# A change to a kernel

A Trainium2 kernel in raw Bass. Each change is traced through the code before it is run; then its result is given, and at the end why.

## The inputs

From the reference program:

~~~python
D_MODEL = 1024
BATCH = 1
SEQ = 512
DEPTH = 1
DEC_BATCH = 8
DEC_SEQ = 1
PAST_LEN = 1024
PAGE_SIZE = 128
H_RET = 8
HD_RET = D_MODEL // 16
RET_CHUNK = 128
RET_THETA = 10000.0
H_NSA = 8
G_NSA = 2
R_NSA = H_NSA // G_NSA
HD_NSA = D_MODEL // 16
CMP_BLK = 64
N_SEL = 16
WINDOW = 512
WIN_QBLK = 128
SEL_QCH = 32
SEL_FORCE = 1.0e4
ROPE_THETA = 500000.0
ROPE_DIMS = HD_NSA // 4
N_MEM = 256
H_MEM = 4
HD_MEM = D_MODEL // 8
PEER_KEYS = 128
PEER_HEADS = 8
PEER_DKEY = 128
PEER_TOPK = 16
PEER_CHUNK = 256
N_EXPERTS = PEER_KEYS * PEER_KEYS
EPS = 1e-6
D_RET = H_RET * HD_RET
D_NSA = H_NSA * HD_NSA
D_MIX = D_RET + D_NSA
D_KV = G_NSA * HD_NSA
D_IN = 4 * D_RET + D_NSA + 6 * D_KV + 3 * H_NSA
kernel_name = 'hymba_retnet_nsa_peer_step'
~~~

The reference program's inputs, by name, type and shape:

~~~text
x_prompt: float32 [1, 512, 1024]
x_sample: float32 [8, 1, 1024]
mem_prompt: float32 [1, 256, 1024]
state_ret: float32 [1, 8, 8, 64, 64]
cache_cmp_k: float32 [1, 80, 2, 128, 64]
cache_cmp_v: float32 [1, 80, 2, 128, 64]
cache_slc_k: float32 [1, 80, 2, 128, 64]
cache_slc_v: float32 [1, 80, 2, 128, 64]
cache_win_k: float32 [1, 8, 2, 512, 64]
cache_win_v: float32 [1, 8, 2, 512, 64]
cache_mem_k: float32 [1, 8, 256, 4, 128]
cache_mem_v: float32 [1, 8, 256, 4, 128]
page_table: int32 [8, 8]
norm_mix_g: float32 [1, 1024]
w_in: float32 [1, 1024, 3352]
ret_gn_g: float32 [1, 512]
cmp_w: float32 [1, 2, 64, 64, 64]
cmp_b: float32 [1, 2, 64]
w_out: float32 [1, 1024, 1024]
norm_mem_g: float32 [1, 1024]
mem_norm_g: float32 [1, 1024]
w_mq: float32 [1, 1024, 512]
w_mk: float32 [1, 1024, 512]
w_mv: float32 [1, 1024, 512]
w_mo: float32 [1, 512, 1024]
norm_ffn_g: float32 [1, 1024]
peer_wq: float32 [1, 1024, 1024]
peer_subkeys: float32 [1, 8, 2, 128, 64]
peer_u: float32 [1, 16384, 1024]
peer_v: float32 [1, 16384, 1024]
norm_final_g: float32 [1024]
~~~

## The kernel

This version passes the check below. Parts that the changes do not touch are left out, as marked.

~~~python
from contextlib import ExitStack
import concourse.bass as bass
from concourse import mybir
ALU = mybir.AluOpType
ACT = mybir.ActivationFunctionType
AX = mybir.AxisListType
F32 = mybir.dt.float32
U32 = mybir.dt.uint32
P = 128
D = 1024
KC = D // P
SEQ = 512
PT = SEQ // P
DB = 8
NT = PT + 1
SAMPLE = PT
H = 8
HD = 64
G = 2
R4 = H // G
CMP = 64
PAST = 1024
PAGES = PAST // P
BG = DB * G
NMEM = 256
HM = 4
HDM = 128
NKEY = 128
TOPK = 16
SLOTS = H * TOPK
D_IN = 4 * 512 + 512 + 6 * P + 3 * H
C_RQ, C_RK, C_RV, C_RG, C_NQ, C_CK, C_CV, C_SK, C_SV, C_WK, C_WV, C_NG = (
    0, 512, 1024, 1536, 2048, 2560, 2688, 2816, 2944, 3072, 3200, 3328)
CHUNKS = [(c, min(512, D_IN - c)) for c in range(0, D_IN, 512)]
EPS = 1e-6
NEG = -1.0e30
RING = 8
TURNS = SLOTS // RING
# ... lines 39 to 44 stand in the diff
STEP_TURNS = ((1, 1), (2, 2), (3, 3), (4, 4), (5, 5), (6, 8), (7, 13), (8, 15), (9, 19), (10, 20), (11, 23),
              (12, 24), (13, 25), (14, 26), (15, 31), (16, 34), (17, 35), (18, 38), (19, 40), (20, 41), (21, 42),
              (22, 43), (23, 44), (24, 45), (25, 50), (26, 51), (27, 52), (28, 57), (29, 58), (30, 61), (31, 69),
              (32, 70))
STEPS_DONE = 99
GELU_A = 0.044715
GELU_B = 0.7978845608028654
def rows_of(t):
    return P if t < PT else DB
class Arena:
    def __init__(self, tensor, at, end):
        self.tensor, self.at, self.end = tensor, at, end
    def take(self, *shape):
        n = 1
        for s in shape:
            n *= s
        a = self.at
        self.at += n
        assert self.at <= self.end, (self.at, self.end)
        v = self.tensor[:, a:a + n]
        names = "abcd"[:len(shape)]
        if len(shape) > 1:
            v = v.rearrange(f"p ({' '.join(names)}) -> p {' '.join(names)}", **dict(zip(names, shape)))
        return v
    def part(self, off, size):
        return Arena(self.tensor, self.at + off, self.at + off + size)
def trunk_kernel(nc, a, c, out):
    with ExitStack() as ctx:
        def sb(name, shape, dt=F32):
            return ctx.enter_context(nc.sbuf_tensor(name, shape, dt))
        def sem(name):
            return ctx.enter_context(nc.semaphore(name))
# ... lines 77 to 81 left out
        sc_cv = scratch("sc_cv", (BG, HD))
        sc_cat = scratch("sc_cat", (2, DB, 512))
        sc_hn = scratch("sc_hn", (DB, D))
        words = 51900
        arena = sb("arena", [P, words])
        base = Arena(arena, 0, words)
        h = base.take(NT, D)
        gain = base.take(3, D)
# ... lines 90 to 101 left out
        cmp_neg = base.take(PT, H)
        own_neg = base.take(256)
        group = base.take(64)
        blk_excl = base.take(16)
        blk_rank = base.take(16)
        page_f = base.take(10)
        row_add = base.take(3)
        iota16 = base.take(16)
        eye8 = base.take(DB, DB)
        mean_sq = base.take(16)
        rstd = base.take(16)
        gn_v = base.take(H)
        gn_r = base.take(H)
        neg_max = base.take(16)
        exp_sum = base.take(2, H)
        gate = base.take(3 * H)
        gate_w = base.take(H)
        drop_neg = base.take(16)
        c_kT = base.take(272)
        c_v = base.take(2, HD)
        col = base.take(160)
        blk_idx = sb("blk_idx", [P, 2], U32)
        row_idx = sb("row_idx", [P, BG], U32)
        page_i = sb("page_i", [P, 10], mybir.dt.int32)
        x0 = base.at
        XW = words - x0
        proj = [base.part(t * D_IN, D_IN).take(D_IN) for t in range(NT)]
        cat = base.part(NT * D_IN, NT * D).take(NT, D)
        r2 = NT * D_IN + NT * D
        MIXC = 512 + P + H * P + NT * 128 + NT * 16 + 512
        R2W = XW - r2 - MIXC
        ar = base.part(XW - MIXC, MIXC)
        gn_gain = ar.take(512)
        tri = ar.take(P)
        decay = ar.take(H, P)
        rot_ret = ar.take(NT, 2, 2, 32)
        rot_nsa = ar.take(NT, 2, 8)
        c_vblk = ar.take(512)
        ar = base.part(r2, R2W)
# ... lines 141 to 150 stand in the diff
        rqT = ar.take(H, P)
        rkT = ar.take(H, P)
        nqT = ar.take(H, P)
        kT = ar.take(2, G, SEQ)
        att = ar.take(H, P)
        probs = ar.take(3, SEQ)
        probsT = ar.take(2, SEQ)
# ... lines 158 to 164 stand in the diff
        cpT = ar.take(P)
        W_BANK, RING_AT, AREA2 = 0, KC * D, 2 * KC * D
        AREA2W = r2 - 2 * D - AREA2
        ar = base.part(r2, XW - r2)
        hn3 = ar.take(NT, D)
        s_all = ar.take(2, H * 256)
        s_held = hn3[:, 3:NT, :].rearrange("p t n -> p (t n)")
        skT = ar.take(H, 256)
        mv = ar.take(2, 512)
        mkT = ar.take(HM, NMEM)
        act_p = ar.take(SLOTS)
        act_part = ar.take(16)
        diag = ar.take(len(PE_SLOTS), P)
# ... lines 178 to 200 left out
        ring = base.part(RING_AT, RING * D).take(RING, D)
        hn_s = base.part(W_BANK, DB * D).take(DB, D)
        ar = base.part(W_BANK, BG * 512)
        key_rows = ar.take(BG, 512)
        val_rows = key_rows
        ar = base.part(W_BANK, BG * 512)
        win_keys = ar.take(BG, 256)
        win_vals = ar.take(BG, 256)
        ar = base.part(W_BANK, BG * 512)
        s_state = ar.take(HD, HD)
        s_prod = ar.take(HD, HD)
        ar = base.part(AREA2, AREA2W)
        q_mask = ar.take(BG, 64)
        own_q = ar.take(BG, 64)
        keyT = ar.take(2, 512)
        cmp_p = ar.take(256)
        ar = base.part(AREA1, AREA1W)
# ... lines 218 to 225 left out
        ar = base.part(W_BANK, KC * D)
        w_mk = ar.take(KC, 512)
        w_mv = ar.take(KC, 512)
# ... lines 229 to 231 left out
        ar = base.part(AREA1, AREA1W)
        mT = ar.take(KC, NMEM)
        mk = ar.take(2, 512)
        ar = base.part(W_BANK, KC * D)
        w_mq2 = ar.take(KC, 512)
        w_mo = ar.take(HM, D)
        w_mq1 = base.part(RING_AT, KC * 512).take(KC, 512)
        mem_piece = base.part(W_BANK, 4 * D).take(4, D)
# ... lines 240 to 245 left out
        front.w_out = front.wq = base.part(RING_AT, KC * D).take(KC, D)
        back.w_out = back.wq = base.part(W_BANK, KC * D).take(KC, D)
        front.w_mq, back.w_mq = w_mq1, w_mq2
        front.hnT = base.part(AREA1, AREA1W).take(KC, front.width)
        catT2 = s_all[:, 1, :].rearrange("p (b k r) -> p b k r", b=2, k=KC)
        front.catT = {t: catT2[:, t % 2] for t in front.tiles}
        ar = base.part(NT * D_IN, 3 * D)
        front.qT_m = ar.take(HM, front.width)
        front.oT_m = ar.take(HM, front.width)
        front.qT_p = base.part(NT * D_IN, 3 * D).take(H, front.width)
        probs_at = s_all[:, 0, :].rearrange("p (x b n) -> p x b n", x=4, b=2)
        front.m_probs, front.m_probsT = probs_at[:, 0], probs_at[:, 1]
        ar = base.part(AREA1, AREA1W)
        back.hnT = ar.take(KC, back.width)
        back.catT = {t: back.hnT[:, :, back.at[t]:back.at[t] + rows_of(t)] for t in back.tiles}
# ... lines 261 to 263 left out
        back.m_probs = ar.take(2, NMEM)
        back.m_probsT = ar.take(2, NMEM)
        ar = base.part(AREA2, AREA2W)
        qm_mask = ar.take(32, 32)
        own_m = ar.take(32, 32)
        mkT_s = ar.take(2, 512)
        ms_probs = ar.take(NMEM)
        ms_probsT = ar.take(2, 32)
        x_in = sem("x_in")
        consts_in = sem("consts_in")
        eps_set = sem("eps_set")
        mean_ready = sem("mean_ready")
        std_ready = sem("std_ready")
# ... lines 277 to 282 stand in the diff
        rotated = sem("rotated")
        rows_stored = sem("rows_stored")
        idx_ready = sem("idx_ready")
        blk_in = [sem("blk_even"), sem("blk_odd")]
        own_blk_in = sem("own_blk_in")
        cmpw_in = sem("cmpw_in")
        blkT_done = sem("blkT_done")
        blkT_ready = sem("blkT_ready")
        cmp_done = sem("cmp_done")
        cmp_ready = sem("cmp_ready")
        vblk_in = sem("vblk_in")
        vblk_zero = sem("vblk_zero")
        headT_done = sem("headT_done")
        headT_ready = sem("headT_ready")
        att_done = sem("att_done")
        att_ready = sem("att_ready")
        vz_ready = sem("vz_ready")
        ret_done = sem("ret_done")
        state_ready = sem("state_ready")
        cs_done = sem("cs_done")
        cs_ready = sem("cs_ready")
# ... lines 304 to 413 left out
        const_loads = [
# ... lines 415 to 417 left out
            (cmp_vis, c["cmp_vis"]), (cmp_neg, c["cmp_neg"]), (rot_ret, c["rot_ret"]), (rot_nsa, c["rot_nsa"]),
# ... lines 419 to 430 left out
        def advance(steps, last):
            while upcoming.setdefault(steps, 0) <= last:
                upcoming[steps] = next(steps)
        upcoming = {}
        block = ctx.enter_context(nc.Block())
        @block.sync
        def _(sp):
            for t in range(NT):
                src = a["x_prompt"][0, t * P:(t + 1) * P, :] if t < PT else a["x_sample"][:, 0, :]
                sp.dma_start(h[0:rows_of(t), t, :], src).then_inc(x_in, 16)
            for i, name in enumerate(("norm_mix_g", "norm_mem_g", "norm_ffn_g")):
                sp.dma_start(gain[:, i, :], a[name].partition_broadcast(P)).then_inc(consts_in, 16)
            for dst, src in const_loads:
# ... lines 444 to 449 stand in the diff
            for t in range(NT):
                sp.wait_ge(rotated, t + 1)
                R = rows_of(t)
                if t < PT:
                    for name, c0 in (("p_cmp_k", C_CK), ("p_cmp_v", C_CV), ("p_slc_k", C_SK), ("p_slc_v", C_SV)):
                        sp.dma_start(out[name][0, 0, t].rearrange("g k d -> k g d"),
                                     proj[t][:, c0:c0 + P].rearrange("p (g d) -> p g d", g=G)
                                     ).then_inc(rows_stored, 16)
                    for name, c0 in (("p_win_k", C_WK), ("p_win_v", C_WV)):
                        sp.dma_start(out[name][0, 0, :, t * P:(t + 1) * P].rearrange("g k d -> k g d"),
                                     proj[t][:, c0:c0 + P].rearrange("p (g d) -> p g d", g=G)
                                     ).then_inc(rows_stored, 16)
                else:
                    for name, c0 in (("s_cmp_k", C_CK), ("s_cmp_v", C_CV), ("s_slc_k", C_SK), ("s_slc_v", C_SV)):
                        sp.dma_start(out[name][0].rearrange("b g x d -> b (g x d)"),
                                     proj[t][0:R, c0:c0 + P]).then_inc(rows_stored, 16)
                    for name, c0 in (("s_win_k", C_WK), ("s_win_v", C_WV)):
                        sp.dma_start(out[name][0, :, :, 511, :], proj[t][0:R, c0:c0 + P].rearrange(
                            "p (g d) -> p g d", g=G)).then_inc(rows_stored, 16)
                    sp.dma_start(sc_heads.rearrange("x b n -> b x n"), proj[t][0:R, 0:5 * 512].rearrange(
                        "p (x n) -> p x n", x=5)).then_inc(rows_stored, 16)
                    sp.dma_start(sc_gates, proj[t][0:R, C_NG:C_NG + 3 * H]).then_inc(rows_stored, 16)
# ... lines 472 to 486 stand in the diff
            sp.dma_start(sc_cv, cv_out[0:BG, :]).then_inc(scratch_stored, 16)
            sp.wait_ge(scratch_stored, 16)
            sp.wait_ge(vblk_zero, 1)
            cvr = sc_cv.rearrange("(n g k) d -> g n k d", g=G, k=2)
            for hh in range(H):
                sp.dma_start(c_vblk[hh * 8:hh * 8 + 8, hh * HD:(hh + 1) * HD], cvr[hh // R4]).then_inc(vblk_in, 16)
            sp.wait_ge(state_ready, PT)
            sp.dma_start(out["p_state"][0, 0].rearrange("h d e -> d h e"), state[0:HD, :, :]).then_inc(state_stored, 16)
            sp.wait_ge(cat_ready, PT)
            sp.wait_ge(state_stored, 16)
            for t in range(2):
                sp.dma_start(mem_x[:, t, :], a["mem_prompt"][0, t * P:(t + 1) * P, :]).then_inc(mem_in, 16)
            sp.dma_start(memn_gain, a["mem_norm_g"].partition_broadcast(P)).then_inc(mem_in, 16)
            w_out = a["w_out"].rearrange("(k p) n -> p k n", p=P)
            sp.dma_start(front.w_out, w_out).then_inc(w_out_in, 16)
# ... lines 502 to 523 left out
            for i, name in ((S_SK, "s_slc_k"), (S_SV, "s_slc_v")):
                src = out[name][0].rearrange("b g x d -> (b g) x d")
                sp.dma_start(s_rows[0:64, i, :], src.broadcast_to((BG, R4, HD))).then_inc(s_rows_in, 16)
            for i, name in ((S_WK, "s_win_k"), (S_WV, "s_win_v")):
                src = out[name][0].rearrange("b g k d -> (b g) k d")[:, 511:512, :]
                sp.dma_start(s_rows[0:64, i, :], src.broadcast_to((BG, R4, HD))).then_inc(s_rows_in, 16)
# ... lines 530 to 543 left out
            sp.dma_start(cat[0:DB, SAMPLE, :].rearrange("p (x n) -> p x n", x=2),
# ... lines 545 to 548 left out
            sp.wait_ge(out_done, 2 * NT)
            sp.dma_start(back.w_mq, w_mq).then_inc(mq_in, 16)
            sp.dma_start(w_mo, w_mo_rows).then_inc(mo_in, 16)
            for piece, (s, v) in enumerate(((qm_done, 2 * HM), (m_keyT_done, DB), (m_keyT_done, 2 * DB),
# ... lines 553 to 557 left out
            sp.wait_ge(mo_done, 2 * NT)
            sp.dma_start(back.wq, wq).then_inc(wq_in, 16)
            sp.wait_ge(hn_ready, 3 * NT + 2)
            sp.dma_start(sc_hn, hn3[0:DB, SAMPLE, :]).then_inc(scratch_stored, 16)
            sp.wait_ge(scratch_stored, 64)
            sp.wait_ge(qp_done, 2 * H)
            sp.dma_start(hn_s.rearrange("p b d -> p (b d)"), sc_hn.rearrange("b d -> (b d)").partition_broadcast(P)).then_inc(hns_in, 16)
            for t in range(NT):
                R = rows_of(t)
                sp.wait_ge(y_ready, t + 1)
                dst = out["y_prompt"][0, t * P:(t + 1) * P, :] if t < PT else out["y_sample"][:, 0, :]
                sp.dma_start(dst, hn3[0:R, t, :]).then_inc(y_stored, 16)
            sp.wait_ge(rows_stored, ROWS_STORED)
            sp.wait_ge(state_stored, 16)
            sp.wait_ge(s_stored, 16)
            sp.wait_ge(scratch_stored, 64)
            sp.wait_ge(y_stored, 16 * (2 + 4 + NT))
# ... lines 575 to 587 stand in the diff
                    ).then_inc(blk_in[n % 2], 16)
            def gather_pages(dst, name, s):
                src = a[name][0].rearrange("n g (q j) d -> (n g q) (j d)", q=16)
                for bg in range(BG):
                    pool.indirect_dma_start(
                        out=dst[:, bg, :], out_offset=None, in_=src,
                        in_offset=bass.IndirectOffsetOnAxis(ap=row_idx[:, bg:bg + 1], axis=0)).then_inc(s, 16)
            pool.wait_ge(mo_done, 2 * len(front.tiles))
            gather_pages(key_rows, "cache_slc_k", key_in[0])
            def gather(name, idx, k):
                pool.indirect_dma_start(
                    out=ring[:, k, :], out_offset=None, in_=a[name][0],
                    in_offset=bass.IndirectOffsetOnAxis(ap=idx, axis=0)).then_inc(row_in[k], 16)
# ... lines 601 to 622 left out
            for t in range(PT):
                for table, name in enumerate(("peer_u", "peer_v")):
                    if t == 0 and table == 0:
                        continue
# ... lines 627 to 631 left out
            pool.wait_ge(routed, H * NT + 1)
            for x, name in enumerate(("peer_u", "peer_v")):
# ... lines 634 to 637 left out
        def _(pe):
# ... lines 639 to 644 left out
            def transpose_rows(src, R):
                n = norms[0]
                norms[0] += 1
                pe.wait_ge(hn_ready, n + 1)
                for half in range(2):
                    bank = claim(half)
                    for q in range(4):
                        k = 4 * half + q
                        ins = pe.transpose(bank[:, q * P:q * P + R], src[0:R, k * P:(k + 1) * P], ident[0:R, 0:R])
                    ins.then_inc(hnT_done, 1)
                    freed[half] = (hnT_ready, 2 * n + half + 1)
            pe.wait_ge(consts_in, 16 * (3 + len(const_loads)))
            for t in range(NT):
# ... lines 658 to 664 stand in the diff
                    R = rows_of(t)
# ... lines 666 to 678 stand in the diff
                for q in range(4):
                    j = 4 * m + q
                    rows, w = blkT[:, m % 2, q, 0:R], cmp_w[:, kind, j, :]
                    if kind == 0:
                        ins = pe.matmul(acc_bank[0:HD, 0:R], w, rows, start=(j == 0), stop=(j == 31))
                    else:
                        ins = pe.matmul(acc_bank[0:R, 0:HD], rows, w, start=(j == 0), stop=(j == 31))
# ... lines 686 to 697 stand in the diff
                for m in range(8):
                    bank = claim(m % 2)
                    for q in range(4):
                        j = 4 * m + q
                        ins = pe.transpose(bank[:, q * P:q * P + R], blk_buf[0:R, unit % 2, j * P:(j + 1) * P],
                                           ident[0:R, 0:R])
                    ins.then_inc(blkT_done, 1)
                    freed[m % 2] = (blkT_ready, 8 * unit + m + 1)
                    if m:
                        cmp_products(unit, m - 1)
                cmp_products(unit, 7)
            def att_scores(t, u):
                kind, hh = divmod(u % 16, H)
# ... lines 711 to 723 left out
            def att_values(t, u):
                kind, hh = divmod(u % 16, H)
# ... lines 726 to 728 left out
                c0 = (C_SV, C_WV)[kind] + hh // R4 * HD
                pe.wait_ge(pT_ready, u + 1)
                for j in range(t + 1):
                    ins = pe.matmul(banks[b][:, hh * HD:(hh + 1) * HD], probsT[:, u % 2, j * P:(j + 1) * P],
                                    proj[j][:, c0:c0 + HD], start=(j == 0), stop=(j == t))
# ... lines 734 to 736 left out
            for t in range(PT):
                pe.wait_ge(rotated, t + 1)
                heads = [C_RQ + HD * x for x in range(H)] + [C_RK + HD * x for x in range(H)] + \
                        [C_NQ + HD * x for x in range(H)] + [C_SK, C_SK + HD, C_WK, C_WK + HD]
                for m in range(7):
                    bank = claim(m % 2)
                    for q in range(4):
                        c0 = heads[4 * m + q]
                        ins = pe.transpose(bank[0:HD, q * P:(q + 1) * P], proj[t][:, c0:c0 + HD], ident)
# ... lines 746 to 759 left out
                for hh in range(H):
                    keys = c_kT[0:HD, 256:272].rearrange("p (n g k) -> p n g k", g=G, k=2)[:, :, hh // R4, :]
# ... lines 762 to 772 left out
                for hh in range(H):
                    pe.matmul(banks[6][0:HD, hh * HD:(hh + 1) * HD], proj[t][:, C_RK + hh * HD:C_RK + (hh + 1) * HD],
                              vz[:, hh, :], start=True, stop=True)
                pe.wait_ge(att_ready, 2 * t + 2)
                for hh in range(H):
                    ins = pe.matmul(banks[5][:, hh * HD:(hh + 1) * HD], att[:, hh, :],
                                    proj[t][:, C_RV + hh * HD:C_RV + (hh + 1) * HD], start=True, stop=True)
# ... lines 780 to 803 left out
            def output_projection(grp, nth):
                for t in grp.tiles:
                    R = rows_of(t)
                    if t == SAMPLE:
                        pe.wait_ge(s_cat_in, 16)
                    for half in range(2):
                        bank = claim(half)
                        for q in range(4):
                            k = 4 * half + q
                            ins = pe.transpose(bank[:, q * P:q * P + R], cat[0:R, t, k * P:(k + 1) * P], ident[0:R, 0:R])
# ... lines 814 to 817 left out
                    for half in range(2):
# ... lines 819 to 821 left out
                        for k in range(KC):
                            ins = pe.matmul(bank[0:R, :], grp.catT[t][:, k, 0:R],
                                            grp.w_out[:, k, half * 512:(half + 1) * 512],
                                            start=(k == 0), stop=(k == KC - 1))
                        ins.then_inc(out_done, 1)
                        freed[b] = (out_added, n + 1)
            def memory_queries(grp, nth):
                for t in grp.tiles:
                    transpose_rows(hn3[:, t, :], rows_of(t))
                pe.wait_ge(mq_in, 16 * nth)
                pe.wait_ge(hnT_ready, 2 * norms[0])
                for hh in range(HM):
# ... lines 834 to 836 left out
                    for k in range(KC):
                        ins = pe.matmul(bank[:, 0:grp.width], grp.w_mq[:, k, hh * P:(hh + 1) * P], grp.hnT[:, k, :],
                                        start=(k == 0), stop=(k == KC - 1))
# ... lines 840 to 842 left out
            def mem_scores(grp, v):
                t, hh = divmod(v, HM)
# ... lines 845 to 849 left out
            def memory_unit(grp, v, last):
                hh = v % HM
                if not last:
# ... lines 853 to 868 left out
            def memory_output(grp, nth):
                pe.wait_ge(mo_in, 16 * nth)
                for t in grp.tiles:
                    R, at = rows_of(t), grp.at[t]
# ... lines 873 to 882 left out
            def normed_rowsT(grp):
                for t in grp.tiles:
                    transpose_rows(hn3[:, t, :], rows_of(t))
            def expert_query(grp, nth, hh):
# ... lines 887 to 892 left out
                for k in range(KC):
                    ins = pe.matmul(bank[:, 0:grp.width], grp.wq[:, k, hh * P:(hh + 1) * P], grp.hnT[:, k, :],
                                    start=(k == 0), stop=(k == KC - 1))
                ins.then_inc(qp_done, 1)
                freed[b] = (qp_ready, n + 1)
            def key_scores_of(grp, t):
                R, at = rows_of(t), grp.at[t]
# ... lines 900 to 912 left out
            pe.wait_ge(hnT_ready, 2 * (NT + 2))
            pe.wait_ge(memw_in, 32)
            for n in range(4):
                w, t = divmod(n, 2)
                b = (6, 7, 2, 3)[n]
                bank = claim(b)
                for k in range(KC):
                    ins = pe.matmul(bank[:, :], mT[:, k, t * P:(t + 1) * P], (w_mk, w_mv)[w][:, k, :],
                                    start=(k == 0), stop=(k == KC - 1))
# ... lines 922 to 952 left out
            def background():
# ... lines 954 to 979 left out
                for kind, nj in enumerate((8, 4)):
                    nc_ = nj // 4
                    keys, vals = ((key_rows, val_rows), (win_keys, win_vals))[kind]
                    pe.wait_ge(key_in[kind], (16 * BG, 16)[kind])
                    for cc in range(nc_):
                        claim(4 + cc)
                    def key_scores(i, gi):
                        bg, cc = divmod(i, nc_)
                        pe.wait_ge(s_keyT_ready, gi + 1)
                        ins = pe.matmul(banks[4 + cc][0:64, :], q_mask[0:HD, bg, :], keyT[0:HD, gi % 2, :],
                                        start=(bg == 0), stop=(bg == BG - 1))
                        return ins
                    for i in range(BG * nc_):
                        bg, cc = divmod(i, nc_)
                        if i and i % 4 == 0:
                            yield 5 + 3 * kind + i / (BG * nc_)
# ... lines 996 to 1004 left out
                    key_scores(BG * nc_ - 1, gi - 1).then_inc(s_sc_done, 1)
# ... lines 1006 to 1016 left out
                    pe.wait_ge(val_in[kind], (16 * BG, 16)[kind])
                    pe.wait_ge(s_pT_ready, 2 + kind)
                    bank = claim(5)
                    for bg in range(BG):
# ... lines 1021 to 1043 left out
                def mem_key_scores(g):
                    b, pair = divmod(g, 2)
# ... lines 1046 to 1051 left out
                for g in range(2 * DB):
                    b, pair = divmod(g, 2)
# ... lines 1054 to 1058 left out
                    for x in range(2):
                        for m in range(2):
                            c0 = m * 512 + (2 * pair + x) * P
                            ins = pe.transpose(bank[:, x * NMEM + m * P:x * NMEM + (m + 1) * P],
                                               mem_piece[:, b % 4, c0:c0 + P], ident)
# ... lines 1064 to 1078 left out
                for b in range(DB):
# ... lines 1080 to 1083 left out
                    for hh in range(HM):
                        cc = hh * DB + b
                        for m in range(2):
                            c0 = m * 512 + hh * P
                            ins = pe.matmul(bank[:, cc:cc + 1], mem_piece[:, b % 4, c0:c0 + P], ms_probsT[:, m, cc:cc + 1],
# ... lines 1089 to 1104 left out
            def v_rows(t, turn):
                first = V_TURN[t]
                for j, k in enumerate(PE_SLOTS):
# ... lines 1108 to 1141 left out
        def _(act):
# ... lines 1143 to 1156 left out
            def copy_rowsT(dst, c0, R):
                n = copied[0]
                copied[0] += 1
                for half in range(2):
                    act.wait_ge(hnT_done, 2 * n + half + 1)
                    act.activation(dst[:, 4 * half:4 * half + 4, c0:c0 + R],
                                   banks[half][:, :].rearrange("p (k r) -> p k r", k=4)[:, :, 0:R],
                                   ACT.Copy).then_inc(hnT_ready, 1)
            act.wait_ge(x_in, 16 * NT)
            act.wait_ge(eps_set, 1)
            for t in range(NT):
                mean_square(h[0:rows_of(t), t, :], sq_junk)
            for t in range(NT):
                copy_rowsT(hnT, t * P, rows_of(t))
            n = 0
            for c0, w in CHUNKS:
                for t in range(NT):
                    R = rows_of(t)
# ... lines 1175 to 1182 stand in the diff
                                   ACT.Copy).then_inc(blkT_ready, 1)
            for t in range(PT):
                for m in range(7):
                    act.wait_ge(headT_done, 7 * t + m + 1)
                    src = banks[m % 2][0:HD, :].rearrange("p (k r) -> p k r", k=4)
                    if m < 6:
                        dst = (rqT, rkT, nqT)[m // 2][0:HD, 4 * (m % 2):4 * (m % 2) + 4, :]
                    else:
                        dst = kT[0:HD, :, :, t * P:(t + 1) * P].rearrange("p x g r -> p (x g) r")
                    act.activation(dst, src, ACT.Copy, scale=0.125 if m in (4, 5) else 1.0).then_inc(headT_ready, 1)
                if t:
                    act.wait_ge(cat_ready, t)
                act.activation(tanh_rg, proj[t][:, C_RG:C_RG + 512], ACT.Tanh, scale=0.5).then_inc(tanh_ready, 1)
                act.activation(gate, proj[t][:, C_NG:C_NG + 3 * H], ACT.Tanh, scale=0.5).then_inc(tanh_ready, 1)
# ... lines 1197 to 1202 left out
                for u in range(2 * H * t, 2 * H * (t + 1)):
                    kind, hh = divmod(u % 16, H)
# ... lines 1205 to 1211 left out
            def rows_transposed(grp):
                for t in grp.tiles:
                    R = rows_of(t)
# ... lines 1215 to 1219 left out
            def tile_norms(grp, s):
                for t in grp.tiles:
                    mean_square(h[0:rows_of(t), t, :], hn3[:, t, :], s, 2 * (t + 1))
            def memory_queries(grp, nth):
                for t in grp.tiles:
                    copy_rowsT(grp.hnT, grp.at[t], rows_of(t))
# ... lines 1226 to 1230 left out
            def memory_unit(grp, v):
                t, hh = divmod(v, HM)
# ... lines 1233 to 1241 left out
            def normed_rowsT(grp):
                for t in grp.tiles:
                    copy_rowsT(grp.hnT, grp.at[t], rows_of(t))
# ... lines 1245 to 1248 left out
            def key_scores_of(t):
                R = rows_of(t)
# ... lines 1251 to 1295 left out
            def background():
# ... lines 1297 to 1311 left out
                for kind, nj in enumerate((8, 4)):
                    for i in range(BG * nj // 4):
                        if i and i % 4 == 0:
                            yield 5 + 3 * kind + i / (BG * nj // 4)
# ... lines 1316 to 1372 left out
            def v_weights(t, turn):
                for j, k in enumerate(PE_SLOTS):
# ... lines 1375 to 1396 left out
        def _(dve):
# ... lines 1398 to 1411 left out
            dve.memset(eps_col, EPS).then_inc(eps_set, 1)
            for t in range(NT):
                args = (hnT_done, 2 * (t - 1)) if t >= 2 else ()
                normed(hn_buf[:, t % 2, :], h[0:rows_of(t), t, :], gain[:, MIX, :], *args).then_inc(hn_ready, 1)
            order(dve.tensor_copy(page_f, page_i[:, :]))
            ts(blk_idx[:, :], page_f[:, 0:2], 4.0, row_add[:, 0:1], ALU.mult, ALU.add).then_inc(idx_ready, 1)
            for g in range(G):
                ins = ts(row_idx[:, g:BG:G], page_f[:, 2:10], 32.0, row_add[:, 1 + g:2 + g], ALU.mult, ALU.add)
            ins.then_inc(idx_ready, 1)
            def rotate(x1, x2, cos, sin, t4):
                tt(t4[0], x1, cos, ALU.mult)
                tt(t4[1], x2, sin, ALU.mult)
                tt(t4[2], x1, sin, ALU.mult)
# ... lines 1425 to 1452 stand in the diff
                    ins = tt(c_v[:, x, :], bank[:, 0:HD], cmp_bv, ALU.add)
                else:
                    ins = tt(cv_out[0:BG, :], bank[0:BG, 0:HD], cmp_bv[0:BG, :], ALU.add)
                ins.then_inc(cmp_ready, 1)
            def wide(v, R, n=H, m=HD):
                return v.unsqueeze(2).broadcast_to((R, n, m))
            def heads(v, n=H):
                return v.rearrange("p (h d) -> p h d", h=n)
            def group_norm(o, sq, mean, R, n, t):
                order(red(mean, o, AX.X, ALU.add))
                order(ts(mean, mean, 1.0 / HD, None, ALU.mult))
                order(tt(o, o, wide(mean, R, n), ALU.subtract))
                order(tt(sq, o, o, ALU.mult))
# ... lines 1466 to 1475 left out
            for t in range(PT):
                o, sq, x3, x4 = (heads(tmp[:, i, :]) for i in range(4))
                if t:
                    dve.wait_ge(ret_done, t)
                tt(vz, heads(proj[t][:, C_RV:C_RV + 512]), wide(zeta, P), ALU.mult).then_inc(vz_ready, 1)
# ... lines 1481 to 1486 left out
                vis = cmp_vis[:, t, :].unsqueeze(1).broadcast_to((P, H, 8))
                neg = cmp_neg[:, t, :].unsqueeze(1).broadcast_to((P, H, 8))
# ... lines 1489 to 1507 left out
                order(tt(tmp[:, 0, :], tmp[:, 0, :], gn_gain, ALU.mult))
                dve.wait_ge(tanh_ready, 2 * t + 2)
                order(stt(out=tmp[:, 1, :], in0=tanh_rg, scalar=1.0, in1=proj[t][:, C_RG:C_RG + 512],
                          op0=ALU.add, op1=ALU.mult))
                stt(out=cat[:, t, 0:512], in0=tmp[:, 0, :], scalar=0.5, in1=tmp[:, 1, :], op0=ALU.mult, op1=ALU.mult)
                order(ts(gate, gate, 0.5, 0.5, ALU.mult, ALU.add))
                gate3 = gate.rearrange("p (h x) -> p h x", x=3)
                nsa = heads(cat[:, t, 512:1024])
# ... lines 1516 to 1537 left out
            def residual(grp, s, added, bank_of):
                for t in grp.tiles:
                    R = rows_of(t)
# ... lines 1541 to 1545 left out
            def tile_norms(grp, g):
                for t in grp.tiles:
                    normed(hn3[:, t, :], h[0:rows_of(t), t, :], gain[:, g, :]).then_inc(hn_ready, 1)
# ... lines 1549 to 1563 left out
            dve.wait_ge(hnT_done, 2 * (NT + 2))
# ... lines 1565 to 1572 left out
            def background():
# ... lines 1574 to 1577 left out
                tt(q_mask[0:64], own_q[0:64], sqT[0:64, :].unsqueeze(1).broadcast_to((64, BG, 64)), ALU.mult
# ... lines 1579 to 1588 left out
                red(s_small[0:64, 32:48].rearrange("p (i k) -> p i k", k=2),
                    s_small[0:64, 0:32].rearrange("p (i g k) -> p i k g", g=G, k=2), AX.X, ALU.add).then_inc(s_imp, 1)
# ... lines 1591 to 1604 left out
                for kind, nj in enumerate((8, 4)):
# ... lines 1606 to 1608 left out
                    for cc in range(nj // 4):
                        if kind == 0:
                            v = "p (j y x) -> p j y x"
                            ins = tt(s_scores[0:64, cc * 512:(cc + 1) * 512].rearrange(v, j=4, y=16),
                                     banks[4 + cc][0:64, :].rearrange(v, j=4, y=16),
                                     drop_neg[0:64, :].unsqueeze(1).unsqueeze(3).broadcast_to((64, 4, 16, 8)), ALU.add)
# ... lines 1615 to 1635 left out
                q_d = row(S_RQ).unsqueeze(2).broadcast_to((64, HD, HD))
                k_d = row(S_RK).unsqueeze(2).broadcast_to((64, HD, HD))
                v_e = row(S_RV).unsqueeze(1).broadcast_to((64, HD, HD))
# ... lines 1639 to 1652 left out
                y3 = row(S_Y).unsqueeze(1)
                group_norm(y3, row(S_U).unsqueeze(1), col[0:64, 9:10], 64, 1, PT)
# ... lines 1655 to 1665 left out
                for v in range(v0, v0 + HM):
# ... lines 1667 to 1670 left out
                    if v == v0:
                        dve.wait_ge(qm_ready, 2 * HM)
                        dve.wait_ge(own_in, 32)
                        tt(qm_mask.rearrange("p c (h b) -> p c h b", h=HM), own_m.rearrange("p c (h b) -> p c h b", h=HM),
                           back.qT_m[:, :, P:P + DB].unsqueeze(1).broadcast_to((P, 32, HM, DB)), ALU.mult
# ... lines 1676 to 1685 left out
            def route_head(t, head):
                R = rows_of(t)
# ... lines 1688 to 1725 left out
                step(tt(cand[0:R, :].rearrange("p (i j) -> p i j", i=TOPK),
                        top_v[0:R, 0, :].unsqueeze(2).broadcast_to((R, TOPK, TOPK)),
                        top_v[0:R, 1, :].unsqueeze(1).broadcast_to((R, TOPK, TOPK)), ALU.add))
                yield
                yield from best16(head_v.unsqueeze(1), head_i[:, :].unsqueeze(1), cand.unsqueeze(1))
# ... lines 1731 to 1738 left out
                for x in range(2):
                    ins = tt(onehot[0:R, x], ab_f[0:R, x, :].unsqueeze(2).broadcast_to((R, TOPK, TOPK)),
                             iota16[0:R].unsqueeze(1).broadcast_to((R, TOPK, TOPK)), ALU.is_equal)
# ... lines 1742 to 1744 left out
                for x in range(2):
                    ins = tt(onehot[0:R, x], onehot[0:R, x], top_f[0:R, x, :].unsqueeze(1).broadcast_to((R, TOPK, TOPK)),
# ... lines 1747 to 1761 left out
            def gates_shifted(t):
                R = rows_of(t)
                b3 = best_v[0:R, t % 2, :].rearrange("p (h k) -> p h k", h=H)
                tt(heads(best_e[0:R, :]), b3, b3[:, :, 0:1].broadcast_to((R, H, TOPK)), ALU.subtract
                   ).then_inc(best_shift, 1)
            def gates_of(t):
                R = rows_of(t)
# ... lines 1769 to 1781 left out
            def final_norm(t):
                R = rows_of(t)
                normed(hn3[:, t, :], h[0:R, t, :], gain[:, 0, :]).then_inc(y_ready, 1)
            V_SLOTS = [k for k in range(RING) if k not in PE_SLOTS]
            def rows16(t, table, i, route=None, steps=None):
# ... lines 1787 to 1789 left out
                for j, (x, k) in enumerate(mine):
# ... lines 1791 to 1863 left out
            tt(coef_m, eye8, coef[:, 0:DB].unsqueeze(1).broadcast_to((P, DB, DB)), ALU.mult).then_inc(coef_ready, 1)
# ... lines 1865 to 1871 left out
def shape_constants():
# ... lines 1873 to 1885 left out
    c["g_chunk"] = np.broadcast_to(np.exp(lg * P)[None, :], (P, H)).astype(f)
    c["gamma1"] = np.tile(np.exp(lg), DB)[:, None].astype(f)
    tok = np.arange(SEQ).reshape(PT, P)
    blk_end = np.arange(8) * CMP + CMP - 1
# ... lines 1890 to 1899 left out
    c["rot_ret"] = np.stack([cos[:, :, None] * scale, sin[:, :, None] * scale], 2).astype(f)
    cos, sin = table(8, 500000.0)
    c["rot_nsa"] = np.stack([cos, sin], 2).astype(f)
    qs = np.arange(64)
    blk = np.arange(256)
    own = (qs[:, None] // H == blk[None, :] // 32) & (qs[:, None] // R4 % G == blk[None, :] // 2 % G)
    c["own_neg"] = np.where(own, 0.0, NEG).astype(f)
    c["group"] = (qs[:, None] // R4 == qs[None, :] // R4).astype(f)
    c["blk_excl"] = np.broadcast_to(np.where(np.arange(16) == 0, 1e4, 0.0), (64, 16)).astype(f)
    c["blk_rank"] = np.broadcast_to(np.arange(1.0, 17.0), (64, 16)).astype(f)
    p = np.arange(P)
    c["row_add"] = np.stack([p % 4, p % 16, p % 16 + 16], 1).astype(f)
    c["iota16"] = np.broadcast_to(np.arange(16), (P, 16)).astype(f)
    c["eye8"] = np.broadcast_to(np.eye(DB), (P, DB, DB)).astype(f)
    c["own_q"] = np.broadcast_to((np.arange(BG)[:, None] == qs[None, :] // R4)[None], (64, BG, 64)).astype(f)
    c["own_m"] = np.broadcast_to(np.eye(32), (P, 32, 32)).astype(f)
    return {k: np.ascontiguousarray(v) for k, v in c.items()}
_DIRECT = ["x_prompt", "x_sample", "mem_prompt", "state_ret", "cache_cmp_k", "cache_cmp_v", "cache_slc_k",
           "cache_slc_v", "cache_win_k", "cache_win_v", "cache_mem_k", "cache_mem_v", "cmp_w", "peer_subkeys",
           "peer_u", "peer_v", "norm_final_g"]
_LAYER = ["norm_mix_g", "w_in", "w_out", "norm_mem_g", "mem_norm_g", "w_mq", "w_mk", "w_mv", "w_mo", "norm_ffn_g",
          "peer_wq"]
_OUTS = [("y_prompt", (1, SEQ, D)), ("y_sample", (DB, 1, D)), ("p_state", (1, 1, H, HD, HD)),
         ("p_cmp_k", (1, 1, PT, G, P, HD)), ("p_cmp_v", (1, 1, PT, G, P, HD)),
         ("p_slc_k", (1, 1, PT, G, P, HD)), ("p_slc_v", (1, 1, PT, G, P, HD)),
         ("p_win_k", (1, 1, G, 512, HD)), ("p_win_v", (1, 1, G, 512, HD)),
         ("p_mem_k", (1, 1, NMEM, HM, HDM)), ("p_mem_v", (1, 1, NMEM, HM, HDM)),
         ("s_state", (1, DB, H, HD, HD)),
         ("s_cmp_k", (1, DB, G, 1, HD)), ("s_cmp_v", (1, DB, G, 1, HD)),
         ("s_slc_k", (1, DB, G, 1, HD)), ("s_slc_v", (1, DB, G, 1, HD)),
         ("s_win_k", (1, DB, G, 512, HD)), ("s_win_v", (1, DB, G, 512, HD))]
def kernel(**inputs):
# ... lines 1932 to 1944 left out
    consts["gn_gain"] = np.broadcast_to(gn[None, :], (P, 512))
    consts["gn_rows"] = np.tile(gn.reshape(H, HD), (DB, 1))
    consts["cmp_bv"] = np.broadcast_to(np.asarray(inputs["cmp_b"])[0, 1][None, :], (P, HD))
# ... lines 1948 to 1964 left out
~~~

## The check

Each version is built for the chip and then run in the instruction-level simulator with its race detector on. The run must end, and the outputs must be finite and agree with the reference within bounds. A version can fail by a data race, a semaphore race, a deadlock, NaN or inf, wrong values, a read of memory that it has not written, or a refusal by the build. The simulator fills memory that was never written with NaN and refuses most reads of bytes that still belong to an earlier tile.

## Change 1, to the kernel above

~~~diff
--- before.py
+++ after.py
@@ -39,6 +39,7 @@
 ROWS = 2 * SLOTS
 PE_SLOTS = (1, 4, 7)
 V_TURN = [(2 * t + 1) * TURNS for t in range(PT)]
+CMP_UNITS = [(0, 0), (0, 1), (1, 0), (1, 1), (0, 2), (1, 2)]
 SCORE_BANKS = (0, 1, 7)
 ROUTE_STEPS = 16
 VALUES_AT = 5
@@ -141,10 +142,12 @@
         hnT = ar.take(KC, 520)
         hn_buf = ar.take(2, D)
         w_buf = ar.take(2, KC, 512)
+        w_last = ar.take(KC, CHUNKS[-1][1])
         sq_junk = cat[:, 0, :]
-        ar = base.part(r2, R2W)
-        blk_buf = ar.take(2, CMP * HD)
-        cmp_w = ar.take(2, 32, HD)
+        rot_t = cat[:, 0, :].rearrange("p (i n) -> p i n", i=4)
+        blk_buf = w_buf.rearrange("p i k n -> p i (k n)")
+        cmp_w = cat[:, 1:NT, :].rearrange("p t n -> p (t n)").rearrange("p (i m e) -> p i m e", i=2, m=32)
+        ar = base.part(r2 + KC * 520, 2 * D)
         blkT = ar.take(2, 4, P)
         cv_out = ar.take(HD)
         ar = base.part(r2, R2W)
@@ -158,7 +161,6 @@
         state = ar.take(H, HD)
         vz = ar.take(H, HD)
         tmp = ar.take(4, 512)
-        rot_t = tmp
         tanh_rg = ar.take(512)
         cs_buf = ar.take(64)
         cp_buf = ar.take(64)
@@ -277,6 +279,7 @@
         hn_ready = sem("hn_ready")
         hnT_done = sem("hnT_done")
         hnT_ready = sem("hnT_ready")
+        w_last_in = sem("w_last_in")
         w_in_loaded = [sem("w_in_even"), sem("w_in_odd")]
         proj_done = sem("proj_done")
         proj_ready = sem("proj_ready")
@@ -444,6 +447,13 @@
                 sp.dma_start(dst[:], src).then_inc(consts_in, 16)
             w_in = a["w_in"].rearrange("(k p) n -> p k n", p=P)
             for i, (c0, n) in enumerate(CHUNKS):
+                if i == 2:
+                    sp.dma_start(w_last, w_in[:, :, CHUNKS[-1][0]:D_IN]).then_inc(w_last_in, 16)
+                    for kind in range(2):
+                        sp.dma_start(cmp_w[:, kind, :, :], a["cmp_w"][0, kind].rearrange(
+                            "j d e -> (j d) e").rearrange("(m q) e -> q m e", q=P)).then_inc(cmpw_in, 16)
+                if i == len(CHUNKS) - 1:
+                    continue
                 if i >= 2:
                     sp.wait_ge(proj_done, NT * (i - 1))
                 sp.dma_start(w_buf[:, i % 2, :, 0:n], w_in[:, :, c0:c0 + n]).then_inc(w_in_loaded[i % 2], 16)
@@ -472,15 +482,10 @@
             ROWS_STORED = 16 * (PT * 6 + 8)
             for name, src in (("s_win_k", "cache_win_k"), ("s_win_v", "cache_win_v")):
                 sp.dma_start(out[name][0, :, :, 0:511, :], a[src][0, :, :, 1:512, :]).then_inc(y_stored, 16)
-            sp.wait_ge(proj_done, NT * len(CHUNKS))
-            for i in range(2):
-                sp.dma_start(cmp_w[:, i, :, :], a["cmp_w"][0, i].rearrange("j d e -> (j d) e").rearrange(
-                    "(m q) e -> q m e", q=P)).then_inc(cmpw_in, 16)
             sp.wait_ge(rows_stored, ROWS_STORED)
             for i, name in enumerate(("p_cmp_k", "p_cmp_v")):
-                n = 3 * i + 2
-                if n >= 2:
-                    sp.wait_ge(blkT_done, 8 * (n - 1))
+                n = 4 + i
+                sp.wait_ge(blkT_done, 8 * (n - 1))
                 sp.dma_start(blk_buf[0:BG, n % 2, :], out[name][0, 0].rearrange(
                     "n g (k j) d -> (n g k) (j d)", k=2)).then_inc(own_blk_in, 16)
             sp.wait_ge(cmp_ready, 6)
@@ -575,13 +580,14 @@
         @block.gpsimd
         def _(pool):
             pool.wait_ge(idx_ready, 2)
-            pool.wait_ge(proj_done, NT * len(CHUNKS))
             for i, name in enumerate(("cache_cmp_k", "cache_cmp_v")):
                 src = a[name][0].rearrange("n g (k j) d -> (n g k) (j d)", k=2)
                 for x in range(2):
-                    n = 3 * i + x
+                    n = 2 * i + x
                     if n >= 2:
                         pool.wait_ge(blkT_done, 8 * (n - 1))
+                    else:
+                        pool.wait_ge(proj_done, NT * (len(CHUNKS) - 2 + n))
                     pool.indirect_dma_start(
                         out=blk_buf[:, n % 2, :], out_offset=None, in_=src,
                         in_offset=bass.IndirectOffsetOnAxis(ap=blk_idx[:, x:x + 1], axis=0)
@@ -658,7 +664,8 @@
                 transpose_rows(hn_buf[:, t % 2, :], rows_of(t))
             n = 0
             for i, (c0, w) in enumerate(CHUNKS):
-                pe.wait_ge(w_in_loaded[i % 2], 16 * (i // 2 + 1))
+                last = i == len(CHUNKS) - 1
+                pe.wait_ge(w_last_in if last else w_in_loaded[i % 2], 16 if last else 16 * (i // 2 + 1))
                 for t in range(NT):
                     if i == 0:
                         pe.wait_ge(hnT_ready, 2 * (t + 1))
@@ -666,13 +673,14 @@
                     b = 2 + n % 4
                     bank = claim(b)
                     for k in range(KC):
-                        ins = pe.matmul(bank[0:R, 0:w], hnT[:, k, t * P:t * P + R], w_buf[:, i % 2, k, 0:w],
+                        ins = pe.matmul(bank[0:R, 0:w], hnT[:, k, t * P:t * P + R],
+                                        w_last[:, k, :] if last else w_buf[:, i % 2, k, 0:w],
                                         start=(k == 0), stop=(k == KC - 1))
                     ins.then_inc(proj_done, 1)
                     n += 1
                     freed[b] = (proj_ready, n)
             def cmp_products(unit, m):
-                kind, x = divmod(unit, 3)
+                kind, x = CMP_UNITS[unit]
                 R = P if x < 2 else BG
                 pe.wait_ge(blkT_ready, 8 * unit + m + 1)
                 acc_bank = banks[4 + unit % 2]
@@ -686,12 +694,12 @@
                 if m == 7:
                     ins.then_inc(cmp_done, 1)
                     freed[4 + unit % 2] = (cmp_ready, unit + 1)
-            for unit in range(6):
-                R = P if unit % 3 < 2 else BG
-                if unit % 3 == 2:
-                    pe.wait_ge(own_blk_in, 16 * (unit // 3 + 1))
+            for unit, (kind, x) in enumerate(CMP_UNITS):
+                R = P if x < 2 else BG
+                if x == 2:
+                    pe.wait_ge(own_blk_in, 16 * (kind + 1))
                 else:
-                    pe.wait_ge(blk_in[unit % 2], 16 * (1 + (unit >= 3)))
+                    pe.wait_ge(blk_in[unit % 2], 16 * (unit // 2 + 1))
                 if unit == 0:
                     pe.wait_ge(cmpw_in, 32)
                 claim(4 + unit % 2)
@@ -1175,8 +1183,8 @@
                     act.wait_ge(proj_done, n + 1)
                     act.activation(proj[t][0:R, c0:c0 + w], banks[2 + n % 4][0:R, 0:w], ACT.Copy).then_inc(proj_ready, 1)
                     n += 1
-            for unit in range(6):
-                R = P if unit % 3 < 2 else BG
+            for unit, (kind, x) in enumerate(CMP_UNITS):
+                R = P if x < 2 else BG
                 for m in range(8):
                     act.wait_ge(blkT_done, 8 * unit + m + 1)
                     act.activation(blkT[:, m % 2, :, 0:R], banks[m % 2][:, :].rearrange("p (k r) -> p k r", k=4)[:, :, 0:R],
@@ -1425,28 +1433,32 @@
                 order(tt(t4[3], x2, cos, ALU.mult))
                 tt(x1, t4[0], t4[1], ALU.subtract)
                 return tt(x2, t4[2], t4[3], ALU.add)
-            dve.wait_ge(proj_ready, NT * len(CHUNKS))
-            for t in range(NT):
-                R = rows_of(t)
-                x = proj[t][0:R, 0:1024].rearrange("p (s h d) -> p s h d", s=2, h=H)
-                tab = [rot_ret[0:R, t, i].unsqueeze(2).broadcast_to((R, 2, H, 32)) for i in range(2)]
-                tv = [rot_t[0:R, i, :].rearrange("p (s h d) -> p s h d", s=2, h=H) for i in range(4)]
-                order(rotate(x[:, :, :, 0:32], x[:, :, :, 32:64], tab[0], tab[1], tv))
-                x = proj[t][0:R, C_NQ:C_NQ + 512].rearrange("p (h d) -> p h d", h=H)
-                tab = [rot_nsa[0:R, t, i].unsqueeze(1).broadcast_to((R, H, 8)) for i in range(2)]
-                tv = [rot_t[0:R, i, 0:64].rearrange("p (h d) -> p h d", h=H) for i in range(4)]
-                order(rotate(x[:, :, 0:8], x[:, :, 8:16], tab[0], tab[1], tv))
-                x = proj[t][0:R, C_CK:C_CK + 768].rearrange("p (y z g d) -> p y z g d", y=3, z=2, g=G)[:, :, 0]
-                tab = [rot_nsa[0:R, t, i].unsqueeze(1).unsqueeze(1).broadcast_to((R, 3, G, 8)) for i in range(2)]
-                tv = [rot_t[0:R, i, 0:48].rearrange("p (y g d) -> p y g d", y=3, g=G) for i in range(4)]
-                rotate(x[:, :, :, 0:8], x[:, :, :, 8:16], tab[0], tab[1], tv).then_inc(rotated, 1)
-                dve.wait_ge(rotated, t + 1)
+            for part, chunk in (("rq", 0), ("rk", 1), ("nq", 4), ("kv", len(CHUNKS) - 1)):
+                for t in range(NT):
+                    R = rows_of(t)
+                    dve.wait_ge(proj_ready, NT * chunk + t + 1)
+                    if part in ("rq", "rk"):
+                        c0, which = (C_RQ, 0) if part == "rq" else (C_RK, 1)
+                        x = proj[t][0:R, c0:c0 + 512].rearrange("p (h d) -> p h d", h=H)
+                        tab = [rot_ret[0:R, t, i, which].unsqueeze(1).broadcast_to((R, H, 32)) for i in range(2)]
+                        tv = [rot_t[0:R, i, :].rearrange("p (h d) -> p h d", h=H) for i in range(4)]
+                        order(rotate(x[:, :, 0:32], x[:, :, 32:64], tab[0], tab[1], tv))
+                    elif part == "nq":
+                        x = proj[t][0:R, C_NQ:C_NQ + 512].rearrange("p (h d) -> p h d", h=H)
+                        tab = [rot_nsa[0:R, t, i].unsqueeze(1).broadcast_to((R, H, 8)) for i in range(2)]
+                        tv = [rot_t[0:R, i, 0:64].rearrange("p (h d) -> p h d", h=H) for i in range(4)]
+                        order(rotate(x[:, :, 0:8], x[:, :, 8:16], tab[0], tab[1], tv))
+                    else:
+                        x = proj[t][0:R, C_CK:C_CK + 768].rearrange("p (y z g d) -> p y z g d", y=3, z=2, g=G)[:, :, 0]
+                        tab = [rot_nsa[0:R, t, i].unsqueeze(1).unsqueeze(1).broadcast_to((R, 3, G, 8)) for i in range(2)]
+                        tv = [rot_t[0:R, i, 0:48].rearrange("p (y g d) -> p y g d", y=3, g=G) for i in range(4)]
+                        rotate(x[:, :, :, 0:8], x[:, :, :, 8:16], tab[0], tab[1], tv).then_inc(rotated, 1)
+                        dve.wait_ge(rotated, t + 1)
             dve.memset(c_vblk[0:64, :], 0.0).then_inc(vblk_zero, 1)
-            for unit in range(6):
+            for unit, (kind, x) in enumerate(CMP_UNITS):
                 dve.wait_ge(cmp_done, unit + 1)
                 bank = banks[4 + unit % 2]
-                x = unit % 3
-                if unit < 3:
+                if kind == 0:
                     R = P if x < 2 else BG
                     ins = ts(c_kT[0:HD, x * P:x * P + R], bank[0:HD, 0:R], cmp_bk[0:HD, :], None, ALU.add)
                 elif x < 2:
~~~

### Trace

1. Hunks in order.
 - `CMP_UNITS`: new unit order, kind-0 and kind-1 cache units first, own-block units (0,2) and (1,2) last.
 - Layout: adds `w_last`; `blk_buf` aliases `w_buf`, `cmp_w` aliases `cat[:, 1:NT]`, `rot_t` aliases `cat[:, 0]`; `blkT` and `cv_out` move to `r2 + KC * 520`.
 - `rot_t = tmp` goes; semaphore `w_last_in` is added.
 - SP: loads `w_last` and `cmp_w` at `i == 2`, skips the last chunk's `w_buf` load, drops the `proj_done` wait, and loads own blocks as n = 4, 5.
 - Pool: gathers as n = 0..3 with staged `proj_done` waits.
 - PE: last chunk reads `w_last`; unit loops, `own_blk_in` and `blk_in` thresholds change.
 - ACT: unit loop only.
 - DVE: rotation split by chunk; unit loop follows `CMP_UNITS`.

2. Shapes and space. D_IN = 3352, so there are 7 chunks and the last is 280 wide. `w_buf` holds 2 × 4096 words, equal to 2 × CMP*HD. `cat[:, 1:NT]` is 4 × 1024 = 4096 = 2 × 32 × 64. `rot_t` gives 4 × 256, and H × 32 = 256. The r2 region needs 4160 + 2048 + 8192 + 2240 = 16640 words. Lines 90 to 101, which set `x0`, are left out, so that total cannot be formed.

3. Does the last chunk read loaded weights? SP's `w_last` load raises `w_last_in` to 16, once, and PE waits `16 if last`. Chunks 0 to 5 alternate halves: i = 2 waits `proj_done` 5, i = 5 waits 20, which covers chunk 3's reads of half 1. PE thresholds on the even semaphore are 16, 32, 48, and each later load is issued only after PE has passed the former threshold. No two loads of one half are in flight together.

4. Can a gather overwrite live weights? n = 0 waits `NT * (7 - 2 + 0)` = 25, covering chunk 4, the last reader of half 0. n = 1 waits 30, covering chunk 5. n = 2 waits `blkT_done` 8 and n = 3 waits 16. PE units 0..3 wait `blk_in` 16, 16, 32, 32 on two semaphores; the second gather on each comes after PE passed the first wait. These four units hold.

5. The `cmp_w` and `rot_t` aliases. `cmp_w` lands in tiles 1 to 4 of `cat`; the early ACT junk is tile 0. PE waits `cmpw_in` 32, the full total of both loads, before unit 0. `sq_junk` shares tile 0 with `rot_t`, but DVE first waits `proj_ready` 1, and ACT's `proj_ready` activations are queued after its mean squares on a FIFO engine. DVE writes `cat[:, t, ...]` only after its own `cmp_done` 6 wait, so the filters have been consumed.

6. Rotation, chunk by chunk. For "rq", t = 0, the wait is 1; for "nq", t = 2, it is 23; for "kv", t = 4, it is 35. ACT counts n with the chunk outside and t inside, so each matches. K/V columns 2560 to 3327 span chunks 5 and 6, and waiting on chunk 6 implies chunk 5. The new table index `rot_ret[0:R, t, i, which]` picks the same cos/sin and q/k axes that the stacked constant builds. `rotated` t+1 comes last for tile t, so readers of `proj[t]` still see every column.

7. Own blocks. SP issues n = 4 after `blkT_done` 24 (unit 2 has left half 0) and n = 5 after 32 (unit 3 has left half 1). Buffer reuse is therefore covered. Both loads then carry `.then_inc(own_blk_in, 16)`.

8. Can PE's two thresholds tell these loads apart? Unit 4 waits `own_blk_in` 16 × 1, unit 5 waits 32. Earlier, the second load waited for `blkT_done` 32, which came from unit 3, and unit 3 followed the wait for 16 at unit 2. That wait had therefore passed before the second load was issued. Now the second load waits for unit 3's last increment, while the wait for 16 stands before unit 4. If the cache units finish before `rows_stored` is full, `blkT_done` is already 32 when SP arrives. SP then issues n = 4 and n = 5 back to back with PE parked on 16.

9. Does the SP queue order the two completions? The Trainium skill's page on DMA says that a semaphore counts up to 16 engines finishing independently, that completion is not FIFO per issuing engine, and that two in-flight DMAs sharing one semaphore can let an early threshold pass before the first has landed. Eight increments from each, for instance, make 16 while half of the n = 4 rows are missing. PE would then transpose `blk_buf[0:BG, 0, ...]` early. Even when n = 4 is quick, nothing makes n = 5's increments follow the unit-4 wait: PE raises `blkT_done` to 32 and only then reaches that wait. No line printed between closes this.

10. `cv_out` at its new place. `blkT` covers r2 offsets 4160 to 5184, `cv_out` 5184 to 5248. In the attention layout `rqT`, `rkT`, `nqT` take 3072 and `kT` 2048, so `att` covers 5120 to 6144 and contains `cv_out`. `cv_out` formerly sat at 13312, past the 12544 words of that layout. SP reads it by DMA into `sc_cv` after `cmp_ready` 6. DVE's `att` writes stand in left-out lines, as does PE's wait on `vblk_in`, so whether that read is ordered before the write is not decided here. It is a possible second fault.

11. Other overlaps. `kT` covers `blkT`, but ACT writes `kT` after `headT_done`, which PE raises after its last product. `vz` and `tmp` lie in `blk_buf`; DVE's `vz` write follows `cmp_done` 6, hence all transposes. `claim` thresholds for banks 4 and 5 stay `cmp_ready` unit + 1.

12. Progress. Gathers need projections only; own blocks need `rotated`, which DVE reaches before any `cmp_done` wait. No cycle appears in the printed waits.

13. Ranking. The shared `own_blk_in` loses its ordering structurally on any schedule, and is met at unit 4, before attention begins. The `cv_out` overlap comes later and rests partly on unseen lines. The expected report is a semaphore race on `own_blk_in`, the wait for 16 being open to increments of both own-block loads.

Verdict before the run: it fails with a semaphore race (chance of passing: 10 in 100).

### Result

The version failed with a semaphore race.

~~~text
SemaphoreRace: PE (I-2201) waits for semaphore $118 own_blk_in >= 16, which can be met by SP (I-137) (incremented it to 16) and also by SP (I-139) (incremented it to 32): on hardware the wait may pass after either.
~~~

## Trying a fix

Step 8 found this. SP (I-137) is the n = 4 load and SP (I-139) the n = 5 load; both raise `own_blk_in`, while PE (I-2201) waits for 16 before unit 4. A repair that keeps both loads on `own_blk_in` and PE's wait for 16 must order the second load's increments after that wait or after the first load's full 16. SP can supply the latter itself.

~~~diff
--- before.py
+++ after.py
@@ -487,4 +487,6 @@
                 n = 4 + i
                 sp.wait_ge(blkT_done, 8 * (n - 1))
+                if i:
+                    sp.wait_ge(own_blk_in, 16)
                 sp.dma_start(blk_buf[0:BG, n % 2, :], out[name][0, 0].rearrange(
                     "n g (k j) d -> (n g k) (j d)", k=2)).then_inc(own_blk_in, 16)
~~~

SP issues n = 5 only after `own_blk_in` holds all 16 increments of n = 4, so PE's wait for 16 has one source and the total stays 32. The new wait depends only on a load already issued, so it adds no cycle. The risk is step 10's overlap: `cv_out` lies inside `att`, and SP's read into `sc_cv` has no printed ordering before DVE's `att` writes. That hidden fault may well show next. Chance of passing: 42 in 100.

The patched version failed with a data race.

~~~text
RaceCondition: Single-core race (core 0)
WRITE(arena) without proper synchronization with prior op READ(arena) that updates scratch_stored to 16, but this WRITE only waited on scratch_stored >= 0. The prior op is SDMA packets on HWDGE queue of SP (qSPDynamicHW) engines 0,1,2,3,4,5,6,7,8,9,10,11,12,13,14,15 (#74 on engine 0).
Prior Instruction I-142 :  SP DMACopy wait:S[cmp_ready]>=6 out=[dt.float32@sc_cv_set:[[64, 16], [1, 64]]] in=[dt.float32@arena_set+36737:[[51900, 16], [1, 64]]] queue=qSPDynamicHW mode=Copy oob_is_err=True cce_op=AluOpType.bypass single_packet=False ant_dge_precooked=True  update:S[scratch_stored]+=16
Current Instruction I-7497 : DVE TensorTensor wait:S[att_done]>=1 out=[dt.float32@arena_set+36673:[[51900, 128], [1, 512]]] in=[dt.float32@bank2_set:[[512, 128], [1, 512]], dt.float32@arena_set+49644:[[51900, 128], [1, 512]]] op=AluOpType.mult  update:S[att_ready]++1
~~~

### A second try, on top of the first

The `own_blk_in` race is gone; the overlap of step 10, which it hid, now shows. I-142 is SP's read of `cv_out` at arena word 36737, after `cmp_ready` 6. I-7497 is DVE's write of 512 words from 36673, which waits `att_done` 1 and covers words up to 37184. Thus r2 is 36737 - 5184 = 31553, and 36673 is r2 + 5120, the start of `att`. DVE has not waited for `scratch_stored`, so it may overwrite the row still being copied. The change set this off by taking `blkT` and `cv_out` from `r2 + KC * 520`. The repair must keep `cv_out` clear of early attention buffers. Its former offset, 8192 + 4096 + 1024 = 13312, lies past their 12544 words; a DVE wait would instead tie attention to that copy.

~~~diff
--- before.py
+++ after.py
@@ -150,5 +150,5 @@
         ar = base.part(r2 + KC * 520, 2 * D)
         blkT = ar.take(2, 4, P)
-        cv_out = ar.take(HD)
+        cv_out = base.part(r2 + 2 * CMP * HD + 2 * 32 * HD + 8 * P, HD).take(HD)
         ar = base.part(r2, R2W)
         rqT = ar.take(H, P)
~~~

Offsets 13312 to 13376 miss the attention layout and `w_last` at 14400. They do fall in half 1 of `blk_buf`, but DVE writes `cv_out` only after `cmp_done` 6, which PE raises after its last transpose of both halves and after waiting for both loads there. Later buffers meet `cv_out` where the passing kernel had it. `blkT` also touches `att`, yet PE has consumed it before `att_done`. A further hidden fault in left-out lines remains the risk. Chance of passing: 86 in 100.

The patched version passed the check.

The run confirms both mends together, though the patched version was not run on a chip; the `cv_out` move was not run alone. Both faults are cured, the first with more order than needed: `own_blk_in` 16 also holds back the n = 5 load, giving up its overlap with n = 4, which separate semaphores would keep. Try 2's "must keep `cv_out` clear" is too strong, since its own DVE wait would do. Try 2 also misnames a number: 31553 is the arena word where the `r2` region starts, that is `x0 + r2`, while `r2` itself is `NT * D_IN + NT * D` = 21880; its offsets within the region stand. Half 1 takes three block loads, n = 1, 3 and 5, not two, and PE has waited for all three before `cmp_done` 6. `cv_out` returns to its old offset; no other printed place needs mending.

## Why change 1 failed

In the kernel before the change the second own-block load also waited for `blkT_done` 32. There unit 3 came after unit 2's wait for 16, so PE had passed that wait first. With unit 3 ahead of unit 4, that protection is gone.

The rule is in the Trainium skill's page on DMA: two loads in flight on one semaphore can fill an early threshold with partial counts. An increment that a wait did not count is safe if it is ordered after that wait, or after the increments that the wait counted. SP's wait for the first load's full 16 supplies the second kind of order.

A chip would be harmed too by that page: unit 4 could transpose stale rows of `blk_buf`, with wrong compressed keys. This was not run on a chip.

The second fault has its own rule: a compute engine may overwrite bytes that a DMA reads only when its write is ordered after that DMA's completion, for instance by a wait for its full completion count, its own or through another engine's, or it must use other bytes. Before the change, `cv_out` at offset 13312 lay past the attention layout, so the early `att` writes needed no such wait.

The trace in hindsight. The forecast was right. Steps 8 and 9 decided it: `blkT_done` 32 precedes unit 4's wait for 16, and DMA completions may mix.

Step 11 is false at "`kT` covers `blkT`": `kT` spans r2 offsets 3072 to 5120, while `blkT` spans 4160 to 5184, so its last 64 words lie under `att`.

Step 10's doubt on `cv_out` was a real second fault, as the first try's run shows once the semaphore race is gone. The patched version puts `cv_out` back at offset 13312, clear of `att`. Step 2 left the space total open, and the build accepted it.

Step 12 is false at "Gathers need projections only": every gather follows Pool's `idx_ready` 2 wait, and n = 2 and n = 3 wait for `blkT_done` 8 and 16, as step 4 says. Those counts come from units 0 and 1, so its finding of no cycle stands.

To carry over. When units are reordered, recheck each semaphore that two DMAs share and that is waited on for the first one's count alone: the wait for the first count must still come before whatever releases the second DMA, or the second must follow the first's full count. Otherwise give each load its own semaphore. When a buffer moves, recheck what other layouts write over it while a DMA or an engine may still use it.
